# A change to a kernel

A Trainium2 kernel in Tile. Each change is traced through the code before it is run; then its result is given, and at the end why.

## The inputs

From the reference program:

~~~python
D_MODEL = 2048
BATCH = 1
SEQ = 512
DEPTH = 1
MIX_WIDTH = D_MODEL
CONV_WIDTH = MIX_WIDTH // 2
CONV_GROUP = 128
CONV_KSIZE = 3
HEAD_DIM = 128
N_HEADS = (MIX_WIDTH - CONV_WIDTH) // HEAD_DIM
N_KV = 2
GROUP_R = N_HEADS // N_KV
ATTN_WIDTH = N_HEADS * HEAD_DIM
KV_WIDTH = N_KV * HEAD_DIM
CMP_BLOCK = 32
CMP_STRIDE = 16
CMP_HIDDEN = 2 * HEAD_DIM
SEL_BLOCK = 64
SEL_TOP_N = 16
WINDOW = 512
Q_BLOCK = 128
ROPE_THETA = 10000.0
D_FF = -(-8 * D_MODEL // (3 * 256)) * 256
IN_WIDTH = 3 * CONV_WIDTH + ATTN_WIDTH + 6 * KV_WIDTH + 3 * N_HEADS
EPS = 1e-6
NEG_INF = -1e30
FORCE_BONUS = 1e4
kernel_name = 'hymba_conv_nsa_adaln_block'
_drawn_inputs = setup_inputs
def setup_inputs(seed: int = 0) -> dict:
    key = jax.random.key(seed)
    ks = jax.random.split(key, 24)
    f32 = jnp.float32
    L = DEPTH
    def nrm(k, shape, s):
        return jax.random.normal(k, shape, f32) * s
    def gain(k, shape):
        return 1.0 + 0.02 * jax.random.normal(k, shape, f32)
    return {
        'x': nrm(ks[0], (BATCH, SEQ, D_MODEL), 1.0),
        'c': nrm(ks[1], (BATCH, D_MODEL), 1.0),
        'positions': jnp.broadcast_to(jnp.arange(SEQ, dtype=jnp.int32), (BATCH, SEQ)),
        'ada_w': nrm(ks[2], (L, D_MODEL, 6 * D_MODEL), 0.5 * D_MODEL ** -0.5),
        'ada_b': nrm(ks[3], (L, 6 * D_MODEL), 0.01),
        'norm_mix': gain(ks[4], (L, D_MODEL)),
        'norm_ffn': gain(ks[5], (L, D_MODEL)),
        'w_in': nrm(ks[6], (L, D_MODEL, IN_WIDTH), D_MODEL ** -0.5),
        'conv_w': nrm(ks[7], (L, CONV_KSIZE, CONV_WIDTH), CONV_KSIZE ** -0.5),
        'cmp_pe_k': nrm(ks[8], (L, CMP_BLOCK, HEAD_DIM), 0.1),
        'cmp_k_w1': nrm(ks[9], (L, CMP_BLOCK, HEAD_DIM, CMP_HIDDEN), (CMP_BLOCK * HEAD_DIM) ** -0.5),
        'cmp_k_b1': nrm(ks[10], (L, CMP_HIDDEN), 0.01),
        'cmp_k_w2': nrm(ks[11], (L, CMP_HIDDEN, HEAD_DIM), CMP_HIDDEN ** -0.5),
        'cmp_pe_v': nrm(ks[12], (L, CMP_BLOCK, HEAD_DIM), 0.1),
        'cmp_v_w1': nrm(ks[13], (L, CMP_BLOCK, HEAD_DIM, CMP_HIDDEN), (CMP_BLOCK * HEAD_DIM) ** -0.5),
        'cmp_v_b1': nrm(ks[14], (L, CMP_HIDDEN), 0.01),
        'cmp_v_w2': nrm(ks[15], (L, CMP_HIDDEN, HEAD_DIM), CMP_HIDDEN ** -0.5),
        'q_norm': gain(ks[16], (L, HEAD_DIM)),
        'k_norm': gain(ks[17], (L, 3, HEAD_DIM)),
        'out_norm_conv': gain(ks[18], (L, CONV_WIDTH)),
        'out_norm_attn': gain(ks[19], (L, ATTN_WIDTH)),
        'w_out': nrm(ks[20], (L, MIX_WIDTH, D_MODEL), MIX_WIDTH ** -0.5),
        'ffn_w1': nrm(ks[21], (L, D_MODEL, D_FF), D_MODEL ** -0.5),
        'ffn_w3': nrm(ks[22], (L, D_MODEL, D_FF), D_MODEL ** -0.5),
        'ffn_w2': nrm(ks[23], (L, D_FF, D_MODEL), D_FF ** -0.5),
    }
def setup_inputs(seed=0):
    import zlib
    import numpy as np
    out = dict(_drawn_inputs(seed))
    spreads = {}
    factors = {'ada_b': 3.836,
     'norm_mix': 7.184,
     'norm_ffn': 8.0,
     'cmp_pe_k': 8.0,
     'cmp_k_b1': 8.0,
     'cmp_pe_v': 3.921,
     'cmp_v_b1': 64.0,
     'q_norm': 8.0,
     'k_norm': 8.0,
     'out_norm_conv': 24.874,
     'out_norm_attn': 24.633}
    for name, (base, spread) in spreads.items():
        noise = np.random.default_rng([zlib.crc32(name.encode()), seed]).standard_normal(out[name].shape)
        drawn = base * np.exp(spread * noise) if base else spread * noise
        out[name] = __import__('jax').numpy.asarray(drawn.astype(out[name].dtype))
    for name, factor in factors.items():
        out[name] = (out[name] * factor).astype(out[name].dtype)
    return out
~~~

## The kernel

This version passes the check below. Parts that the changes do not touch are left out, as marked.

~~~python
from contextlib import ExitStack
import numpy as np
import concourse.bass as bass
import concourse.tile as tile
from concourse import mybir
from concourse._compat import with_exitstack
F32 = mybir.dt.float32
F32R = mybir.dt.float32r
I32 = mybir.dt.int32
AF = mybir.ActivationFunctionType
ALU = mybir.AluOpType
AX = mybir.AxisListType.X
PSUM = bass.MemoryType.PSUM
P = 128
D = 2048
S = 512
NT = S // P
KC = D // P
HD = 128
NH = 8
NKV = 2
R = NH // NKV
FF = 5632
IN_W = 5656
CMP_BLOCK = 32
CMP_STRIDE = 16
NC_ = (S - CMP_BLOCK) // CMP_STRIDE + 1
NP_ = NKV * NC_
EPS = 1e-6
# ... lines 30 to 36 stand in the diff
ROUND = 1.5 * 2.0 ** 23
PI_IN = 3.1415925
def shape_constants():
    q = np.arange(P)
    ident = np.eye(P, dtype=np.float32)
    causal = np.where(q[None, :] <= q[:, None], 0.0, NEG).astype(np.float32)
    t = np.arange(NT)[None, :, None] * P + q[:, None, None]
    end = np.arange(32)[None, None, :] * CMP_STRIDE + CMP_BLOCK - 1
    seen = (end <= t) & (np.arange(32)[None, None, :] < NC_)
    c01 = seen.astype(np.float32).reshape(P, NT * 32)
    cadd = np.where(seen, 0.0, NEG).astype(np.float32).reshape(P, NT * 32)
    half = np.arange(0, HD, 2, dtype=np.float32) / np.float32(HD)
    inv = (1.0 / (np.float32(10000.0) ** half)).astype(np.float32)
    inv = np.broadcast_to(inv, (P, HD // 2))
    ones = np.ones((P, P), np.float32)
    return np.ascontiguousarray(np.concatenate([ident, ones, causal, cadd, c01, inv], axis=1), np.float32)
CONST_W = 2 * P + 2 * NT * 32 + HD // 2 + P
@with_exitstack
def block_kernel(ctx: ExitStack, tc: tile.TileContext, a: dict, out: bass.AP):
    nc = tc.nc
    w_in, ada_w, w_out = a["w_in"][0], a["ada_w"][0], a["w_out"][0]
    w1, w3, w2 = a["ffn_w1"][0], a["ffn_w3"][0], a["ffn_w2"][0]
    x = a["x"][0]
    def pool(name, bufs=1, stack=ctx, **kw):
        return stack.enter_context(tc.tile_pool(name=name, bufs=bufs, reuse_waits="tile", **kw))
    cp = pool("const")
    def rings(stack, raw, split):
        return (pool("raw", raw, stack=stack), pool("hi", split, stack=stack), pool("lo", split, stack=stack))
    def load_split(ring, src, ko, n, q=nc.sync):
        m = ko * n
        raw = ring[0].tile([P, 1024], F32, tag="raw", name="raw")
        hi = ring[1].tile([P, 1024], F32R, tag="hi", name="whi")
        lo = ring[2].tile([P, 1024], F32R, tag="lo", name="wlo")
        q.dma_start(raw[:, :m].rearrange("p (k n) -> p k n", k=ko), src)
        nc.scalar.copy(hi[:, :m], raw[:, :m])
        nc.vector.tensor_sub(lo[:, :m], raw[:, :m], hi[:, :m].bitcast(F32))
        return tuple(t[:, :m].rearrange("p (k n) -> p k n", k=ko) for t in (hi, lo))
    def mm3(ps, lhs, rhs, first, last):
        nc.tensor.matmul(ps, lhs[0], rhs[1], start=first, stop=False)
        nc.tensor.matmul(ps, lhs[1], rhs[0], start=False, stop=False)
        nc.tensor.matmul(ps, lhs[0], rhs[0], start=False, stop=last)
    def weave(work, side, n):
        due = 0.0
        for _ in work:
            due += n
            while due >= 1:
                next(side, None)
                due -= 1
        for _ in side:
            pass
    def rows(w, k0, ko, c0, n):
        return w[k0 * P:(k0 + ko) * P, c0:c0 + n].rearrange("(k p) n -> p k n", p=P)
    def parts():
        hi = act1.tile([P, S], F32R, tag="ahi", name="ahi")
        lo = act2.tile([P, S], F32R, tag="alo", name="alo")
        return hi, lo
    def rsqrt(dst, ss, width):
        nc.scalar.activation(dst, ss, AF.Sqrt, scale=1.0 / width, bias=eps_t)
        nc.vector.reciprocal(dst, dst)
    ring = rings(ctx, 4, 3)
    accp = pool("acc", 2)
    act1_, act2_ = ExitStack(), ExitStack()
    act1 = pool("act1", KC, stack=act1_)
    act2 = pool("act2", KC, stack=act2_)
    mst = ExitStack()
    mp = pool("masks", 1, stack=mst)
    st0 = ExitStack()
    sp = pool("start", 1, stack=st0)
    cT = cp.tile([P, KC], F32, name="cT")
    nc.sync.dma_start(cT, a["c"].rearrange("b (p k) -> p (b k)", p=P))
    nc.scalar.activation(cT, cT, AF.Silu)
    aring = pool("araw", 8, stack=st0)
    AK = 4
    xts = []
    const = cp.tile([P, 2 * P], F32, name="const")
    masks = mp.tile([P, CONST_W - 2 * P], F32, name="masks")
    nc.scalar.dma_start(const, a["shape_const"][:, 0:2 * P])
    for i in range(NT):
        xt = aring.tile([P, D], F32, tag="araw", name="xt")
        nc.sync.dma_start(xt, x[i * P:(i + 1) * P, :])
        xts.append(xt)
    ident, ones = const[:, 0:P], const[:, P:2 * P]
    causal = masks[:, 0:P]
    cadd = masks[:, P:P + NT * 32].rearrange("p (i n) -> p i n", i=NT)
    c01 = masks[:, P + NT * 32:P + 2 * NT * 32].rearrange("p (i n) -> p i n", i=NT)
    inv = masks[:, P + 2 * NT * 32:P + 2 * NT * 32 + HD // 2]
    eps_t = cp.tile([P, 1], F32, name="eps_t")
    nc.vector.memset(eps_t, EPS)
    ROWS = {"norm_mix": KC, "norm_ffn": KC, "out_norm_conv": 8, "conv_w": 24, "out_norm_attn": 8}
    nrow = sum(ROWS.values())
    NB6 = 6 * KC
    cols = cp.tile([P, nrow], F32, name="cols")
    bcol = cp.tile([P, NB6], F32, name="bcol")
    gsc = cp.tile([P, 2, KC], F32, name="gsc")
    shf = cp.tile([P, 2, KC], F32, name="shf")
    gts = cp.tile([P, NT, 3 * NH], F32, name="gts")
    ada_v = ada_w.rearrange("(p k) n -> p k n", k=KC)
    def ada(ring, width, c0, n, got, bias=False):
        acc = accp.tile([P, 512], F32, tag="acc", name="acc")[:, :n]
        step = min(width // n, KC)
        if bias:
            nc.gpsimd.memset(acc, 0.0)
            nc.sync.dma_start(acc[0:1, :], a["ada_b"][:, c0:c0 + n])
        for k0 in range(0, KC, step):
            raw = ring.tile([P, width], F32, tag="araw", name="araw")
            rv = raw[:, :step * n].rearrange("p (k n) -> p k n", k=step)
            nc.sync.dma_start(rv, ada_v[:, k0:k0 + step, c0:c0 + n])
            for k in range(k0, k0 + step):
                w, s = rv[:, k - k0, :], cT[:, k:k + 1]
                if k == 0 and not bias:
                    nc.vector.tensor_scalar(acc, w, s, None, op0=ALU.mult)
                else:
                    nc.vector.scalar_tensor_tensor(acc, w, s, acc, op0=ALU.mult, op1=ALU.add)
            yield
        got.append(acc)
    def ada_cols(psum_tile, acc, which, m, k0, n):
        ps = psum_tile()
        for c in range(n):
            cs = slice(c * P, (c + 1) * P)
            nc.tensor.transpose(ps[:, cs], acc[:, cs], ident)
        d = (gsc if m else shf)[:, which, k0:k0 + n]
        nc.vector.reduce_sum(d, ps[:, :n * P].rearrange("p (c q) -> p c q", c=n), axis=AX)
        b0 = (which * 3 + m) * KC + k0
        nc.vector.tensor_add(d, d, bcol[:, b0:b0 + n])
        if m:
            g0 = at[("norm_mix", "norm_ffn")[which]] + k0
            nc.vector.scalar_tensor_tensor(d, d, 1.0, cols[:, g0:g0 + n], op0=ALU.add, op1=ALU.mult)
    def quarters(t):
        ps = aux()
        for j in range(4):
            nc.tensor.matmul(ps[32 * j:32 * j + 32, :P], ones[:, 0:32], t[:, j * P:(j + 1) * P], start=True, stop=True,
                             skip_group_check=True)
        return ps[:, :P]
    def row_of(row, t):
        nc.gpsimd.dma_start(row.rearrange("o (j t) -> (o j) t", j=4), t[0:P:32, :P])
    def ada_bcast(row, small, dst, acc):
        nc.scalar.copy(small, quarters(acc))
        row_of(row, small)
        nc.gpsimd.dma_start(dst, row.to_broadcast([P, 512]))
    pp = pool("ps", 4, space=PSUM)
    main = lambda: pp.tile([P, S], F32, tag="main", name="main")
    aux = lambda: pp.tile([P, S], F32, tag="aux", name="aux")
    kvp = ExitStack()
    kp = pool("kvraw", 1, stack=kvp, side="right")
    ksv = kp.tile([P, NT, 512], F32, name="ksv")
# ... lines 182 to 187 stand in the diff
    def x_turned():
        k = 0
        for n in (7,) + (1,) * (KC - 7):
            pss = [(main if c < 4 and n > 1 else aux)() for c in range(n)]
            for i in range(NT):
                for c in range(n):
                    cs = slice((k + c) * P, (k + c + 1) * P)
                    nc.tensor.transpose(pss[c][:, i * P:(i + 1) * P], xts[i][:, cs], ident)
            for c in range(n):
                t = act2.tile([P, S], F32, tag="alo", name="xnT")
                (nc.vector.tensor_copy if (k + c) % 2 else nc.scalar.copy)(t, pss[c])
                xnT.append(t)
            k += n
            yield
    pre = [aring.tile([P, D], F32, tag="araw", name="araw").rearrange("p (k m n) -> p k m n", k=AK, m=2)
           for _ in range(KC // AK)]
    def early_loads():
        for t, raw in enumerate(pre):
            for m in range(2):
                nc.sync.dma_start(raw[:, :, m, :], ada_v[:, t * AK:(t + 1) * AK, m * D:m * D + 2 * P])
    def start_steps(k0, cn):
        an, nq = cn * P, 2 * cn
        acc = accp.tile([P, 512], F32, tag="acc", name="acc")[:, :nq * P]
        if k0 < 2:
            raws = [t[:, :, :, k0 * P:(k0 + 1) * P] for t in pre]
        def load(k):
            raw = aring.tile([P, D], F32, tag="araw", name="araw").rearrange("p (k n) -> p k n", k=AK)
            for m in range(2):
                c0 = m * D + k0 * P
                nc.gpsimd.dma_start(raw[:, :, m * an:(m + 1) * an], ada_v[:, k:k + AK, c0:c0 + an])
            return raw
        own = {0: AK, 1: 2 * AK}.get(k0, KC - (2 * AK if k0 < 10 else AK))
        rest = []
        for k in range(0, KC, AK):
            raw = raws[k // AK] if k0 < 2 else load(k)
            if k < own:
                with tc.issue_after(lows[-1]) if k0 in (1, 2) else ExitStack():
                    for kk in range(AK):
                        w, s = raw[:, kk, :, :] if k0 < 2 else raw[:, kk, :nq * P], cT[:, k + kk:k + kk + 1]
                        to = acc.rearrange("p (m n) -> p m n", m=2) if k0 < 2 else acc
                        if k + kk == 0:
                            nc.vector.tensor_scalar(to, w, s, None, op0=ALU.mult)
                        else:
                            nc.vector.scalar_tensor_tensor(to, w, s, to, op0=ALU.mult, op1=ALU.add)
                yield
            else:
                rest += [(crep[:, k + kk, :], raw[:, kk]) for kk in range(AK)]
        ps = aux()
        rest.append((ones[:, 0:32], acc))
        for r, (lhs, w) in enumerate(rest):
            for j in range(nq):
                nc.tensor.matmul(ps[32 * j:32 * j + 32, :P], lhs,
                                 w[:, j, :] if len(w.shape) == 3 else w[:, j * P:(j + 1) * P], start=r == 0,
                                 stop=r == len(rest) - 1, skip_group_check=True)
        m = 32 * nq
        asb = sp.tile([P, P], F32, tag="asb", name="asb", bufs=2)
        nc.scalar.copy(asb[:m], ps[:m, :P])
        nc.tensor.matmul(ps[:, 256:256 + nq], asb[:m], ident[:m, 0:m:32], start=True, stop=True, skip_group_check=True)
        yield
        for m, d in ((1, gsc), (0, shf)):
            d = d[:, 0, k0:k0 + cn]
            nc.vector.tensor_add(d, ps[:, 256 + m * cn:256 + (m + 1) * cn], bcol[:, m * KC + k0:m * KC + k0 + cn])
            if m:
                g0 = at["norm_mix"] + k0
                nc.vector.scalar_tensor_tensor(d, d, 1.0, cols[:, g0:g0 + cn], op0=ALU.add, op1=ALU.mult)
    vrow = sp.tile([nrow, P], F32, name="vrow")
    brow = sp.tile([NB6, P], F32, name="brow")
    at, r0 = {}, 0
    for name, n in ROWS.items():
        src = a[name].rearrange("l (k p) -> (l k) p", p=P) if name != "conv_w" else \
            a[name][0].rearrange("t (k p) -> (t k) p", p=P)
        nc.scalar.dma_start(vrow[r0:r0 + n, :], src)
        at[name] = r0
        r0 += n
    nc.scalar.dma_start(brow, a["ada_b"].rearrange("l (k p) -> (l k) p", p=P))
    early_loads()
    junk = raw_kv.rearrange("p m g s -> p (m g s)")
    h1, h2 = slice(0, D // 2), slice(D // 2, D)
    q1, q2 = slice(0, 768), slice(768, D)
    warm = sp.tile([P, 1], F32, name="warm")
    nc.scalar.activation(warm, cT[:, 0:1], AF.Square)
    nc.scalar.activation(warm, warm, AF.Sqrt)
    def squares(i):
        sh = sp.tile([P, 2], F32, name=f"sh{i}")
        nc.scalar.activation(junk[:, h1], xts[i][:, h1], AF.Square, accum_out=sh[:, 0:1])
        nc.vector.scalar_tensor_tensor(junk[:, h2], xts[i][:, h2], 1.0, xts[i][:, h2], op0=ALU.mult, op1=ALU.mult,
                                       accum_out=sh[:, 1:2])
        return sh
    def scaled(i, sh):
        ss = sp.tile([P, 1], F32, name=f"ss{i}")
        nc.vector.tensor_add(ss, sh[:, 0:1], sh[:, 1:2])
        rsqrt(ss, ss, D)
        nc.scalar.activation(xts[i][:, q1], xts[i][:, q1], AF.Identity, scale=ss)
        return nc.vector.tensor_scalar(xts[i][:, q2], xts[i][:, q2], ss, None, op0=ALU.mult)
    for i in range(2):
        scaled(i, squares(i))
    sh2, sh3 = squares(2), squares(3)
    scaled(2, sh2)
    normed = scaled(3, sh3).ins
    hT = []
    turned = x_turned()
    next(turned)
    with tc.issue_after(normed):
        for dst, src, n in ((cols, vrow, nrow), (bcol, brow, NB6)):
            ps = aux()
            nc.tensor.transpose(ps[:, :n], src, ident[:n, :n])
            nc.vector.tensor_copy(dst, ps[:, :n])
    ps_kv = [main() for _ in range(4)]
# ... lines 296 to 302 stand in the diff
        for k in range(k0, k0 + n):
            h = raw_kv[:, 0, k % 2, :]
            nc.scalar.activation(h, xnT[k], AF.Identity, scale=gsc[:, 0, k:k + 1], bias=shf[:, 0, k:k + 1])
            hi, lo = parts()
            nc.scalar.copy(hi, h)
            lows.append(nc.vector.tensor_sub(lo, h, hi.bitcast(F32)).ins)
            hT.append((hi, lo))
        w = load_split(ring, rows(w_in, k0, n, CKC, 512), n, 512) if k0 else first[0]
        for c in range(4):
# ... lines 312 to 328 stand in the diff
                for k in ks:
                    mm3(ps, [h[:, tok] for h in hT[k]], [t[:, (k - ks[0]) % 2, :] for t in ws[(k - ks[0]) // 2]],
                        k == ks[0], k == ks[-1])
                if k0 == 0:
                    nc.scalar.copy(dst[:, i, :], ps)
                else:
                    nc.vector.tensor_add(dst[:, i, :], ps, dst[:, i, :])
                yield
    for i, step in enumerate(PLAN):
        weave(start_columns(*step), start_steps(*PLAN[i + 1]) if i + 1 < len(PLAN) else iter(()), 0.7)
    for m in range(2):
# ... lines 340 to 350 stand in the diff
    gad = [dram.tile([1, 512], F32, name=f"gad{n}") for n in range(4)]
    rsd = [dram.tile([1, S], F32, name=f"rsd{c}") for c in range(8)]
    def ffn_part(ring_, width, j):
        got = []
        if j < 8:
            m, j = 1 - j % 2, j // 2
            yield from ada(ring_, width, (3 + m) * D + j * 512, 512, got)
            ada_cols(aux, got[0], 1, m, 4 * j, 4)
        else:
            cs = slice((j - 8) * 512, (j - 7) * 512)
            yield from ada(ring_, width, 5 * D + cs.start, 512, got, bias=True)
            nc.scalar.copy(got[0][:, :P], quarters(got[0]))
            row_of(gfd[:, cs], got[0])
        yield
    def ffn_parts(ring_, width, js):
        for j in js:
            yield from ffn_part(ring_, width, j)
    def beside(work, side, n):
        due = 0.0
        for t, _ in enumerate(work):
            due += n[min(t, len(n) - 1)]
            while due >= 1:
                next(side, None)
                due -= 1
            yield
    qk = ExitStack()
    qp = pool("qkv", 1, stack=qk)
    qT = [qp.tile([P, R, S], F32, name=f"qT{g}") for g in range(NKV)]
    kT = [[qp.tile([P, S], F32, name=f"kT{b}{g}") for g in range(NKV)] for b in range(2)]
    vv = [qp.tile([P, NT, NKV * HD], F32, name=f"vv{b}") for b in range(2)]
    v4 = [qp.tile([P, R * HD], F32, name=f"v4{g}") for g in range(NKV)]
    kcT = qp.tile([P, NKV * 32], F32, name="kcT")
    for g in range(NKV):
        nc.gpsimd.memset(v4[g], 0.0)
    nc.gpsimd.memset(kcT, 0.0)
    rp_ = ExitStack()
    rp = pool("rope", 1, stack=rp_, side="right")
    rt = pool("ropet", 1, stack=rp_, side="right")
    ag_ = ExitStack()
    C, Z = {}, {}
    for name, nt in (("q", NT), ("c", 1), ("s", NT), ("w", NT)):
        C[name] = rp.tile([P, nt, HD], F32, name=f"C{name}")
        Z[name] = rp.tile([P, nt, HD], F32, name=f"Z{name}")
    ag = pool("angle", 1, stack=ag_, side="right")
    posi = ag.tile([P, NT + 1], I32, name="posi")
    nc.vector.memset(posi, 0)
    nc.sync.dma_start(posi[:, 0:NT], a["positions"].rearrange("b (i p) -> p (b i)", p=P),
                      allow_slow_non_contiguous=True)
    ends = a["positions"][:, CMP_BLOCK - 1::CMP_STRIDE].rearrange("b n -> n b")
    for g in range(NKV):
        nc.sync.dma_start(posi[g * NC_:(g + 1) * NC_, NT:NT + 1], ends, allow_slow_non_contiguous=True)
    pos = ag.tile([P, NT + 1], F32, name="pos")
    nc.vector.tensor_copy(pos, posi)
    ang = ag.tile([P, 2, NT + 1, HD // 2], F32, name="ang")
    kk_ = ag.tile([P, 2, NT + 1, HD // 2], F32, name="kk_")
    for i in range(NT + 1):
        nc.vector.tensor_scalar(ang[:, 0, i, :], inv, pos[:, i:i + 1], None, op0=ALU.mult)
    nc.vector.tensor_scalar(kk_[:, 0], ang[:, 0], 1.0 / (2 * np.pi), 0.25, op0=ALU.mult, op1=ALU.add)
    nc.vector.tensor_scalar(kk_[:, 1], ang[:, 0], 1.0 / (2 * np.pi), None, op0=ALU.mult)
    nc.vector.tensor_scalar(kk_, kk_, ROUND, ROUND, op0=ALU.add, op1=ALU.subtract)
    nc.vector.tensor_copy(ang[:, 1], ang[:, 0])
    for part in (PI2_A, PI2_B, PI2_C):
        nc.vector.scalar_tensor_tensor(ang, kk_, -part, ang, op0=ALU.mult, op1=ALU.add)
    nc.vector.tensor_scalar(ang[:, 0], ang[:, 0], np.pi / 2, None, op0=ALU.add)
    nc.vector.tensor_scalar(ang, ang, PI_IN, -PI_IN, op0=ALU.min, op1=ALU.max)
    nc.scalar.activation(ang, ang, AF.Sin)
    gains = ag.tile([P, 4, HD], F32, name="gains")
    nc.sync.dma_start(gains[:, 0, :], a["q_norm"].to_broadcast([P, HD]))
    for m in range(3):
        nc.sync.dma_start(gains[:, 1 + m, :], a["k_norm"][0, m:m + 1, :].to_broadcast([P, HD]))
    for name, m, t0, t1, n in (("q", 0, 0, NT, P), ("c", 1, NT, NT + 1, NP_), ("s", 2, 0, NT, P), ("w", 3, 0, NT, P)):
        f = SCALE if name == "q" else 1.0
        for h in range(2):
            d, e = slice(h * 64, h * 64 + 64), slice(64 - h * 64, 128 - h * 64)
            nt = t1 - t0
            gd = gains[:n, m, None, d].to_broadcast([n, nt, 64])
            ge = gains[:n, m, None, e].to_broadcast([n, nt, 64])
            nc.vector.scalar_tensor_tensor(C[name][:n, :, d], ang[:n, 0, t0:t1, :], f, gd, op0=ALU.mult, op1=ALU.mult)
            nc.vector.scalar_tensor_tensor(Z[name][:n, :, d], ang[:n, 1, t0:t1, :], f * (2 * h - 1), ge,
                                           op0=ALU.mult, op1=ALU.mult)
# ... lines 431 to 453 left out
    def turn_q(g, i, u):
        pt = aux()
        for h in range(R):
            nc.tensor.transpose(pt[:, h * P:(h + 1) * P], u[:, h, :], ident)
        nc.scalar.copy(qT[g][:, :, i * P:(i + 1) * P], pt.rearrange("p (h t) -> p h t", h=R))
    def take_kv(b, i, src):
        turn_kv(b, i, norm_kv(b, i, src))
    def norm_kv(b, i, src):
        nc.scalar.copy(vv[b][:, i, :], src[:, NKV * HD:])
        return normed_rope(src[:, :NKV * HD].rearrange("p (g d) -> p g d", g=NKV), NKV, "sw"[b], i)
    def turn_kv(b, i, u):
        pt = aux()
        for g in range(NKV):
            nc.tensor.transpose(pt[:, g * P:(g + 1) * P], u[:, g, :], ident)
        for g in range(NKV):
            nc.vector.tensor_copy(kT[b][g][:, i * P:(i + 1) * P], pt[:, g * P:(g + 1) * P])
    def token_block(w, c0, lhs, order, pst):
        for j in range(0, KC, 2):
            ws = load_split(ring, rows(w, order[j], 2, c0, 512), 2, 512)
            for i in range(NT):
                for kk in range(2):
                    mm3(pst[i], lhs(order[j] + kk, i), [t[:, kk, :] for t in ws], j + kk == 0, j + kk == KC - 1)
            yield
    def h_tok(k, i):
        return [h[:, i * P:(i + 1) * P] for h in hT[k]]
    HS, HK = S // 2, KC // 2
    every = list(range(KC))
# ... lines 481 to 483 left out
    def compress():
        per = cpool.tile([P, 2, HD], F32, tag="per", name="per")[:CMP_BLOCK]
# ... lines 486 to 489 left out
        for m in range(2):
            pt = aux()
            nc.tensor.transpose(pt[:, :CMP_BLOCK], per[:, m, :], ident[:CMP_BLOCK, :CMP_BLOCK])
            nc.vector.tensor_copy(peT[:, m, :], pt[:, :CMP_BLOCK])
        def blocks(m, l):
            t = cpool.tile([P, 8, NKV, NC_], F32, tag=f"blocks{m}", name=f"blocks{m}", bufs=2)
            h = l // 16 * 16
            for g in range(NKV):
                src = raw_kv[:, m, g, h:h + NC_ * 16].rearrange("p (n r) -> p r n", r=16)[:, l - h:l - h + 8, :]
                nc.vector.tensor_add(t[:, :, g, :], src, peT[:, m, l:l + 8, None].to_broadcast([P, 8, NC_]))
            return t
        ph = aux()
        at_m = (slice(0, NP_), slice(64, 64 + NP_))
        places = [t[:, i:i + 2, :].rearrange("p a (b h) -> p (a b) h", b=2) for t in (ksv, q0) for i in (0, 2)]
        def load_k(l):
            raw = ring[0].tile([P, 1024], F32, tag="raw", name="raw")
            rv = raw.rearrange("p (l h) -> p l h", l=4)
# ... lines 507 to 514 left out
        for l in range(0, CMP_BLOCK, 4):
            if l % 8 == 0:
                bl = [blocks(m, l) for m in range(2)]
            if l == 24:
                late = [cpool.tile([P, 8, NKV, NC_], F32, tag=f"blocks{m}", name="late", bufs=2)
                        .rearrange("p l g n -> p (l g n)") for m in range(2)]
                for m, b1n in enumerate(("cmp_k_b1", "cmp_v_b1")):
                    nc.gpsimd.dma_start(late[0][at_m[m], :256], a[b1n].to_broadcast([NP_, 256]))
                cw2 = [[late[1][:, 0:P], late[1][:, P:2 * P]], [late[1][:, 2 * P:3 * P], late[0][:, 2 * P:3 * P]]]
                for m, w2n in enumerate(("cmp_k_w2", "cmp_v_w2")):
                    for h in range(2):
                        nc.gpsimd.dma_start(cw2[m][h], a[w2n][0, h * P:(h + 1) * P, :])
            yield
# ... lines 528 to 530 left out
            for ll in range(4):
                for m in range(2):
                    nc.tensor.matmul(ph[at_m[m], 0:256], bl[m][:, l % 8 + ll, :, :].rearrange("p g n -> p (g n)"),
                                     rvs[m][:, ll, :], start=l + ll == 0, stop=l + ll == CMP_BLOCK - 1,
                                     skip_group_check=True)
            if l + 16 < CMP_BLOCK:
                vs.append(load_v(l + 16))
# ... lines 538 to 542 left out
        yield
        yield
        yield
        for h in range(2):
            pt = aux()
            nc.tensor.transpose(pt[:, :P], hid[:, h * P:(h + 1) * P], ident)
            for m in range(2):
                nc.vector.tensor_copy(hidT[:, m, h, :], pt[:, at_m[m]])
        pk = aux()
# ... lines 552 to 554 left out
        yield
        pt = aux()
        nc.tensor.transpose(pt[:, :NP_], u[:, 0, :], ident[:NP_, :NP_])
        for g in range(NKV):
            nc.vector.tensor_copy(kcT[:, g * 32:g * 32 + NC_], pt[:, g * NC_:(g + 1) * NC_])
        hrep = cpool.tile([P, 2, HD], F32, tag="per", name="hrep").rearrange("p h (r n) -> p h r n", r=R)
        nc.gpsimd.memset(hrep, 0.0)
        for g in range(NKV):
# ... lines 563 to 565 left out
            pv = aux()
# ... lines 567 to 571 left out
        yield
    def before_attention():
        behind = None
        for i in range(2 * NT):
# ... lines 576 to 582 left out
            yield
        behind()
        yield from compress()
    first_tile = []
    def conv_tile(c, k):
        raw = ring[0].tile([P, 1024], F32, tag="raw", name="raw")
        hi = ring[1].tile([P, 1024], F32R, tag="hi", name="whi")
        lo = ring[2].tile([P, 1024], F32R, tag="lo", name="wlo")
        m = 2 * 3 * P
        src = w_in[k * P:(k + 2) * P, 0:3 * 1024].rearrange("(k p) (b n) -> p k b n", p=P, b=3)
        rv = raw[:, :m].rearrange("p (k b n) -> p k b n", k=2, b=3)
        for kk in range(2):
            nc.sync.dma_start(rv[:, kk], src[:, kk, :, c * P:(c + 1) * P])
        nc.scalar.copy(hi[:, :m], raw[:, :m])
        return hi, lo, nc.vector.tensor_sub(lo[:, :m], raw[:, :m], hi[:, :m].bitcast(F32)).ins
    def token_blocks():
        for c0, take in ((CKW, lambda i, ps: take_kv(1, i, ps)), (CQ + 512, lambda i, ps: take_q(1, i, ps))):
            pst = [main() for _ in range(NT)]
            yield from token_block(w_in, c0, h_tok, every, pst)
            if c0 == CQ + 512:
                first_tile.append(conv_tile(0, 0))
# ... lines 604 to 606 left out
            for i, ps in enumerate(pst):
# ... lines 608 to 620 left out
    for g in range(NKV):
        for b in range(2):
            nc.scalar.copy(khi[g][:, b, :], kT[b][g])
# ... lines 624 to 628 left out
    def attention_steps():
        units = [(g, i) for g in range(NKV) for i in range(NT)]
        plan = [[] for _ in range(R * len(units) + R + 5)]
        for u, (g, i) in enumerate(units):
            o = {}
            t = R * u + 2
            plan[t - 2].append(lambda g=g, i=i, o=o: cmp_products(g, i, o))
            plan[t - 1].append(lambda g=g, i=i, o=o: cmp_scores(g, i, o))
            plan[t].append(lambda g=g, i=i, o=o: cmp_turn(g, i, o))
            plan[t + 1].append(lambda g=g, i=i, o=o: cmp_out(g, i, o))
            for h in range(R):
                s = {}
                if h % 2 == 0:
                    plan[t + h - 1].append(lambda g=g, i=i, h=h, o=o: query_parts(g, i, o, h))
                plan[t + h].append(lambda g=g, i=i, h=h, s=s, o=o: scores(g, i, h, s, o))
                plan[t + h + 1].append(lambda g=g, i=i, h=h, s=s: turn(g, i, h, s))
                plan[t + h + 2].append(lambda g=g, i=i, h=h, s=s, o=o: values(g, i, h, s, o))
            plan[t + R + 2].append(lambda g=g, i=i, o=o: head_norm(g, i, o))
            plan[t + R + 3].append(lambda g=g, i=i, o=o: head_turn(g, i, o))
        for stages in plan:
            for stage in reversed(stages):
                stage()
            yield
    def gates(g, i, h0, n):
        return gts[:, i, :].rearrange("p (h b) -> p h b", b=3)[:, g * R + h0:g * R + h0 + n]
    def queries(g, i, h):
        return qT[g][:, h, i * P:(i + 1) * P]
    def cmp_products(g, i, o):
        pc = aux()
        for h in range(R):
            nc.tensor.matmul(pc[h * 32:(h + 1) * 32, :P], kcT[:, g * 32:(g + 1) * 32], queries(g, i, h),
                             start=True, stop=True, skip_group_check=True)
        o["scT"] = ap_.tile([P, P], F32, tag="scT", name="scT")
        nc.scalar.copy(o["scT"], pc[:, :P])
    def cmp_scores(g, i, o):
        pc = aux()
        nc.tensor.transpose(pc[:, :P], o["scT"], ident)
# ... lines 666 to 669 left out
        nc.vector.reduce_max(mx, sc, axis=AX)
        nc.vector.tensor_sub(sc, sc, mx[:, :, None].to_broadcast([P, R, 32]))
        nc.scalar.activation(sc, sc, AF.Exp)
        nc.vector.reduce_sum(mx, sc, axis=AX)
# ... lines 674 to 677 left out
    def cmp_turn(g, i, o):
        pt = aux()
        nc.tensor.transpose(pt[:, :P], o["sc"].rearrange("p h n -> p (h n)"), ident)
        nc.scalar.copy(o["scT"], pt[:, :P])
    def cmp_out(g, i, o):
        po = aux()
        nc.tensor.matmul(po, o["scT"], v4[g], start=True, stop=True)
        o["o4"] = ap_.tile([P, R, HD], F32, tag="o4", name="o4")
        nc.scalar.copy(o["o4"], po.rearrange("p (h d) -> p h d", h=R))
# ... lines 687 to 695 left out
    def query_parts(g, i, o, h):
        hi, lo = o["q", h // 2] = [ap_.tile([P, 2, P], F32R, tag=t, name=t) for t in ("qhi", "qlo")]
        src = qT[g][:, h:h + 2, i * P:(i + 1) * P]
        nc.scalar.copy(hi, src)
        nc.vector.tensor_sub(lo, src, hi.bitcast(F32))
    def scores(g, i, h, s, o):
# ... lines 702 to 704 left out
        wide, one = both(aux, i)
        b0 = 0
        for w in wide:
            n = w.shape[1]
            mm3(w, [q[:, h % 2, :] for q in o["q", h // 2]], [t[g][:, b0:b0 + n, :L] for t in kp2], True, True)
            b0 += n
        b0 = 0
        for w in wide:
# ... lines 713 to 715 left out
            nc.vector.tensor_reduce(nm[:, b0:b0 + n], w, axis=AX, op=ALU.max, negate=True)
# ... lines 717 to 722 left out
    def turn(g, i, h, s):
        wide, one = both(aux, i)
        for b in range(2):
            for kb in range(i + 1):
                ks = slice(kb * P, (kb + 1) * P)
                nc.tensor.transpose(one[b][:, ks], s["p"][b][:, ks], ident)
        tw, s["pT"] = both(ptile, i)
        for w, t in zip(wide, tw):
            nc.scalar.copy(t, w)
    def values(g, i, h, s, o):
        po = aux()
# ... lines 734 to 748 left out
    def head_turn(g, i, o):
        pt = aux()
        for h in range(R):
            nc.tensor.transpose(pt[:, h * P:(h + 1) * P], o["o4"][:, h, :], ident)
        gain = cols[:, at["out_norm_attn"] + g * R:at["out_norm_attn"] + (g + 1) * R, None].to_broadcast([P, R, P])
        nc.vector.tensor_mul(qT[g][:, :, i * P:(i + 1) * P], pt.rearrange("p (h t) -> p h t", h=R), gain)
    yT = [None] * KC
    def y_parts(ks):
        for k in ks:
            src = qT[(k - 8) // R][:, k % R, :] if k >= 8 else yc[k]
            yT[k] = parts()
            for h, t in enumerate(yT[k]):
                part = src[:, h * HS:(h + 1) * HS]
                nc.scalar.copy(t[:, 0:HS], part)
                nc.vector.tensor_sub(t[:, HS:S], part, t[:, 0:HS].bitcast(F32))
    def conv(c):
        pst = {b: main() for b in (1, 2, 0)}
        m = 2 * 3 * P
        for k in range(0, KC, 2):
# ... lines 768 to 775 left out
            for b in (1, 2, 0):
                for kk in range(2):
                    s = slice((kk * 3 + b) * P, (kk * 3 + b + 1) * P)
                    mm3(pst[b], [hi[:, s], lo[:, s]], hT[k + kk], k + kk == 0, k + kk == KC - 1)
                yield
# ... lines 781 to 783 left out
        nc.scalar.copy(cc, pst[1])
# ... lines 785 to 792 left out
        normed_later.append((c, y, sq))
    normed_later, scaled_later = [], []
    def norm_y():
        for c, y, sq in normed_later:
# ... lines 797 to 802 left out
            scaled_later.append((y, gain, rs))
# ... lines 804 to 808 left out
    def convs():
        for c in range(8):
            yield from conv(c)
# ... lines 812 to 814 left out
        def tile(self, shape, dtype, tag, name):
            free = [kT[0][0], kT[1][0], kT[0][1], kT[1][1], *((yc[7], yc[6]) if self.n < 112 else (v4[0],))]
            self.n += 1
            return free[self.n % len(free)]
    def gates_beside():
        places = Places()
        yield from ffn_parts(places, 512, range(3, 11))
        yield from ada(places, 512, 2 * D, 512, acc_g, bias=True)
# ... lines 823 to 839 left out
    x2T = hp.tile([P, KC, S], F32, name="x2T")
# ... lines 841 to 852 left out
    def x2_turned(n):
        for k in range(4 * n, 4 * n + 4):
            ps = aux()
            for i in range(NT):
                nc.tensor.transpose(ps[:, i * P:(i + 1) * P], x2s[n][:, i, (k % 4) * P:(k % 4 + 1) * P], ident)
            nc.scalar.activation(x2T[:, k, :], ps, AF.Identity, scale=gsc[:, 1, k:k + 1])
    def x2_half_turned(h):
        for k0 in (12, 14):
            ps = aux()
# ... lines 862 to 873 left out
    def after_taken(side):
        while True:
# ... lines 876 to 878 left out
            yield
    def beside_block(n, ga):
# ... lines 881 to 884 left out
        for t, _ in enumerate(after_taken(side)):
# ... lines 886 to 893 left out
            yield
# ... lines 895 to 906 left out
    def norm_half(h):
        if not norm:
            norm["rb"] = aux()
        rb = norm["rb"]
        cs = slice(h * HS, (h + 1) * HS)
        for i in (2 * h, 2 * h + 1):
            dg = norm[i] = tp.tile([P, P], F32, tag="dg", name="dg")
            r2 = tp.tile([P, 1], F32, tag="r2", name="r2")
            nc.vector.reduce_sum(r2, ss2[:, i, :], axis=AX)
            rsqrt(r2, r2, D)
            nc.vector.tensor_scalar(dg, ident, r2, None, op0=ALU.mult)
            nc.tensor.matmul(rb[:, i * P:(i + 1) * P], ones, dg, start=True, stop=True)
        nc.scalar.copy(rbs[:, cs], rb[:, cs])
# ... lines 920 to 922 left out
    def modulated(h, k0, n):
# ... lines 924 to 928 left out
        for k in range(k0, k0 + n):
            if h:
                one = hC[p][:, k % HK, :]
            else:
                one = act1.tile([P, S], F32R, tag="ahi", name=f"hC{p}")
                hC.setdefault(p, []).append(one)
            src, sh = x2T[:, k, cs], shf[:, 1, k:k + 1]
            nc.scalar.activation(one[:, 0:HS], src, AF.Identity, bias=sh)
            last = nc.vector.scalar_tensor_tensor(one[:, HS:S], src, sh, one[:, 0:HS].bitcast(F32), op0=ALU.add,
# ... lines 938 to 945 left out
    def h_parts(p, src, k0, n):
        hi, lo = hC[p][:, k0:k0 + n, 0:HS], hC[p][:, k0:k0 + n, HS:S]
        nc.scalar.copy(hi, src)
        nc.vector.tensor_sub(lo, src, hi.bitcast(F32))
    def last_block_steps(order, pst, first_half):
        c0, kept = 3 * 512, {}
        for j in range(0, KC, 2):
            rg = (ring[0], keep, keep) if j == HK else ring
            ws = load_split(rg, rows(w_out, order[j], 2, c0, 512), 2, 512)
            if j >= HK:
                kept[j] = ws
            for i in range(NT if j < HK else 2):
                for kk in range(2):
                    mm3(pst[i], y_tok(order[j] + kk, i), [t[:, kk, :] for t in ws], j + kk == 0, j + kk == KC - 1)
            yield
        residual(3, ga, pst, range(2))
        js = list(range(HK + 2, KC, 2)) + [HK]
        for j in js:
            if j == js[2]:
                first_half()
            for i in range(2, NT):
                for kk in range(2):
                    mm3(pst[i], y_tok(order[j] + kk, i), [t[:, kk, :] for t in kept[j]], False, j == HK and kk == 1)
            yield
# ... lines 970 to 1001 left out
    def blocks(u):
        b = {}
        pl = zone[1] if u in zoned else ring[0]
        for name in (11, "t", 22, 12, 21):
            pl_, tag = (t2p, "t2") if name == "t" else (pl, "raw")
# ... lines 1007 to 1011 left out
    def block(u, q):
        return rows(w1 if q % 10 == 1 else w3, 0 if q < 20 else HK, HK, u * P, P)
    hi_ins = [None]
    def w_hi(t):
        hi = ring[1].tile([P, HK * P], F32R, tag="hi", name="whi")
        hi_ins[-1] = nc.scalar.copy(hi, t).ins
        return hi
    lo_ins = [None]
    def w_lo(t, hi):
        lo = ring[2].tile([P, HK * P], F32R, tag="lo", name="wlo")
        lo_ins[-1] = nc.vector.tensor_sub(lo, t, hi.bitcast(F32)).ins
        return lo
    def product(ps, wt, p, first, last):
        ks = [slice(k * P, (k + 1) * P) for k in range(HK)]
        for k in range(HK):
            nc.tensor.matmul(ps, wt[0][:, ks[k]], hc(p, k), start=first and k == 0, stop=False, skip_group_check=True)
        for k in range(HK):
            nc.tensor.matmul(ps[:, HS:], wt[1][:, ks[k]], hc(p, k)[:, 0:HS], start=False, stop=last and k == HK - 1,
                             skip_group_check=True)
# ... lines 1031 to 1033 left out
    def take(to, ps):
        nc.scalar.copy(to, ps[:, 0:HS])
# ... lines 1036 to 1065 left out
    def plain_steps():
# ... lines 1067 to 1069 left out
        def make(u, q, w, j):
            o = os[u]
            def load():
                t = o["b"][q] = ring[0].tile([P, HK * P], F32, tag="raw", name="raw")
# ... lines 1074 to 1076 left out
            def one(s, i):
                if j == 0:
                    o[w, i] = (main, aux)[w]()
                product(o[w, i], (s["hi"], s["lo"]), 1 + 2 * i + j, j == 0, j == 1)
            def mm(s):
                one(s, 0)
                if j == 0 and len(three) < 3:
                    three.append((one, s))
# ... lines 1085 to 1103 left out
    def strassen_steps(u):
# ... lines 1105 to 1135 left out
        def make(p, q, total, bank, first, last):
            def mm(s):
                if first:
                    o[bank] = (main if bank == "x" else aux)()
                product(o[bank], (s["hi"], s["lo"]), p, first, last)
# ... lines 1141 to 1163 left out
    for u in range(PLAIN, NU):
# ... lines 1165 to 1168 left out
        if late:
            order.append(late)
# ... lines 1171 to 1201 left out
    for n, s in enumerate(order):
# ... lines 1203 to 1245 left out
    def a_parts_(b, p):
# ... lines 1247 to 1266 left out
        A_["first"] = nc.scalar.copy(hi[:, :n], src).ins
        A_["last"] = nc.vector.tensor_sub(lo[:, :n], src, hi[:, :n].bitcast(F32)).ins
        A_[b, p] = hi, lo
    def w_load(b, p, j):
# ... lines 1271 to 1273 left out
        def place():
            W["n"] = W.get("n", -1) + 1
            m = W["n"] % 10
            pl, tag = (ring[0], "raw") if m < 4 else (t2p, "t2") if m < 6 else (wz, "w")
# ... lines 1278 to 1301 left out
    def w_split(b, p, j):
# ... lines 1303 to 1305 left out
        lo = ring[2].tile([P, HN], F32R, tag="lo", name="wlo")
        W["last"] = nc.vector.tensor_sub(lo, t, hi.bitcast(F32)).ins
        W[b, p, j] = hi, lo
    def banks(b, p):
        pools = (main, aux) if b % 2 == 0 else (aux, main)
        return {5: "y", 3: "y", 2: "z"}.get(p, "x"), pools[p in (5, 3, 2)]
    def multiply(b, p, js, done=None):
# ... lines 1313 to 1317 left out
        if (b, p, js) == (0, 1, [0]):
            hi, lo = W[b, p, 0]
            for m, (x_, w) in enumerate(((ahi, lo), (ahi, hi), (alo, hi))):
                for t in range(2):
                    for c in range(2):
                        nc.tensor.matmul(ps[2 * t + c], x_[:, 0, t * P:(t + 1) * P], w[:, c * 512:(c + 1) * 512],
                                         start=m == 0, stop=False, skip_group_check=True)
            return
        for t in range(2):
            tok = slice(t * P, (t + 1) * P)
            for c in range(2):
                cs = slice(c * 512, (c + 1) * 512)
                for j in js:
                    hi, lo = W[b, p, j]
                    for m, (x_, w) in enumerate(((ahi, lo), (alo, hi), (ahi, hi))):
                        nc.tensor.matmul(ps[2 * t + c], x_[:, j, tok], w[:, cs],
                                         start=m == 0 and j == 0 and p in (1, 5, 2),
                                         stop=m == 2 and j == GS[b] - 1 and p in (3, 2, 4), skip_group_check=True)
                if done:
                    done(t, c)
    def evict(b, p):
# ... lines 1339 to 1342 left out
        for t in range(2):
            for h in range(2):
# ... lines 1345 to 1347 left out
                if b == 0 and p in (2, 5, 6, 4):
                    nc.scalar.copy(y, ps)
                else:
                    nc.vector.tensor_add(y, ps, y)
            if last and p in (3, 7, 2):
                due.append((2 * r + t, c))
# ... lines 1354 to 1401 left out
    with tc.issue_after(A_["last"]), tc.issue_after(A_["first"]), tc.issue_after(W["last"]), tc.issue_after(W["hi"]):
# ... lines 1403 to 1405 left out
    for n, (b, p, j) in enumerate(units):
# ... lines 1407 to 1421 left out
                gf = krp.tile([P, GM, S], F32, tag="k0", name="k0").rearrange("p j s -> p (j s)")[:, :D]
# ... lines 1423 to 1442 left out
INS = ["x", "c", "positions", "ada_w", "ada_b", "norm_mix", "norm_ffn", "w_in", "conv_w", "cmp_pe_k", "cmp_k_w1",
# ... lines 1444 to 1460 left out
~~~

## The check

Each version is built for the chip and then run in the instruction-level simulator with its race detector on. The run must end, and the outputs must be finite and agree with the reference within bounds. A version can fail by a data race, a semaphore race, a deadlock, NaN or inf, wrong values, a read of memory that it has not written, or a refusal by the build. The simulator fills memory that was never written with NaN and refuses most reads of bytes that still belong to an earlier tile. Tile gives a tile its slot at its first write; tiles of one tag take their slots in the order in which the code first writes them, while other ready work may be reordered; a deadlock over slots is found when the kernel is built.

## Change 1, to the kernel above

~~~diff
--- before.py
+++ after.py
@@ -30,7 +30,7 @@
 NEG = -1e30
 SCALE = HD ** -0.5
 CQ, CKC, CVC, CKS, CKW = 3072, 4096, 4352, 4608, 5120
-CGL = IN_W - P
+CGL = IN_W - 32
 PI2_A = 6.28125
 PI2_B = float(np.float32(np.floor((2 * np.pi - PI2_A) * 2.0 ** 20) / 2.0 ** 20))
 PI2_C = float(np.float32(2 * np.pi - PI2_A - PI2_B))
@@ -182,6 +182,8 @@
     q0 = kp.tile([P, NT, 512], F32, name="q0")
     raw_kv = kp.tile([P, 2, NKV, S], F32, name="raw_kv")
     PLAN = [(0, 1), (1, 1)] + [(k, 2) for k in range(2, KC, 2)]
+    glw = sp.tile([P, KC, 32], F32, name="glw")
+    gsum = sp.tile([P, 32], F32, name="gsum")
     crep = sp.tile([P, KC, 32], F32, name="crep")
     nc.vector.tensor_copy(crep, cT[:, :, None].to_broadcast([P, KC, 32]))
     xnT = []
@@ -296,7 +298,10 @@
     ps_gl = aux()
     lows = []
     steps = start_steps(*PLAN[0])
-    first = [load_split(ring, rows(w_in, 0, 1, c0, n), 1, n) for c0, n in ((CKC, 512), (CGL, P), (CKS, 512), (CQ, 512))]
+    first = [load_split(ring, rows(w_in, 0, 1, c0, n), 1, n) for c0, n in ((CKC, 512), (CKS, 512), (CQ, 512))]
+    nc.scalar.dma_start(glw, w_in[:, CGL:].rearrange("(k p) n -> p k n", p=P))
+    nc.vector.reduce_sum(gsum, ident.rearrange("p (j c) -> p c j", j=4), axis=AX)
+    glh = []
     nc.sync.dma_start(masks, a["shape_const"][:, 2 * P:])
     weave(steps, turned, 3.0)
     def start_columns(k0, n):
@@ -312,17 +317,25 @@
             for kk in range(n):
                 mm3(ps_kv[c], [t[:, kk, c * P:(c + 1) * P] for t in w], hT[k0 + kk], k0 + kk == 0, k0 + kk == KC - 1)
             yield
-        w = load_split(ring, rows(w_in, k0, n, CGL, P), n, P) if k0 else first[1]
-        for kk in range(n):
-            mm3(ps_gl, [t[:, kk, :] for t in w], hT[k0 + kk], k0 + kk == 0, k0 + kk == KC - 1)
-        yield
+        if (k0 + n) % 4 == 0:
+            if not glh:
+                for name in ("glhi", "gllo"):
+                    glh.append(sp.tile([P, KC, 32], F32R, name=name))
+                nc.scalar.copy(glh[0], glw)
+                nc.vector.tensor_sub(glh[1], glw, glh[0].bitcast(F32))
+            for m, (w, h) in enumerate(((0, 1), (1, 0), (0, 0))):
+                for j in range(4):
+                    k = k0 + n - 4 + j
+                    nc.tensor.matmul(ps_gl[32 * j:32 * j + 32, :], glh[w][:, k, :], hT[k][h], start=k < 4 and m == 0,
+                                     stop=k >= KC - 4 and m == 2, skip_group_check=True)
+            yield
         for c0, dst, ends in ((CKS, ksv, (0, 1, 2, 4, 8, 12, 16)), (CQ, q0, (0, 1, 2, 6, 10, 14, 16))):
             if k0 + n not in ends:
                 continue
             ks = range(ends[ends.index(k0 + n) - 1], k0 + n)
             m = min(len(ks), 2)
             ws = [load_split(ring, rows(w_in, k, m, c0, 512), m, 512) for k in ks[::2]] if k0 else \
-                [first[2 if c0 == CKS else 3]]
+                [first[1 if c0 == CKS else 2]]
             for i in range(NT):
                 ps = aux()
                 tok = slice(i * P, (i + 1) * P)
@@ -340,11 +353,12 @@
         for g in range(NKV):
             (nc.vector.tensor_copy if g else nc.scalar.copy)(raw_kv[:, m, g, :], ps_kv[m * NKV + g])
     gl = accp.tile([P, S], F32, tag="acc", name="acc")
-    nc.scalar.activation(gl[96:P, :], ps_gl[96:P, :], AF.Sigmoid)
+    nc.scalar.copy(gl, ps_gl)
+    pt = aux()
     for i in range(NT):
-        pt = aux()
-        nc.tensor.transpose(pt[:, 0:32], gl[96:P, i * P:(i + 1) * P], ident[96:P, 96:P])
-        nc.vector.tensor_copy(gts[:, i, :], pt[:, 8:32])
+        nc.tensor.matmul(pt[:, 32 * i:32 * i + 32], gl[:, i * P:(i + 1) * P], gsum, start=True, stop=True,
+                         skip_group_check=True)
+    nc.scalar.activation(gts, pt[:, :NT * 32].rearrange("p (i n) -> p i n", i=NT)[:, :, 8:32], AF.Sigmoid)
     st0.close()
     dram = ctx.enter_context(tc.tile_pool(name="spill", bufs=1, space=bass.MemoryType.DRAM))
     gfd = dram.tile([1, D], F32, name="gfd")
~~~

### Trace

1. The diff, hunk by hunk.
 - `CGL` goes from `IN_W - P` = 5528 to `IN_W - 32` = 5624.
 - `sp` gains `glw` [128,16,32] and `gsum` [128,32], both F32.
 - `first` drops its CGL entry. A scalar-queue DMA fills `glw`, a `reduce_sum` fills `gsum`, and `glh = []` is added.
 - The per-step `mm3` into `ps_gl` becomes, on some steps, twelve matmuls into four 32-partition slices. Two F32R tiles `glhi` and `gllo` are made in `sp`. The `first` indices become 1 and 2.
 - The gate tail: a copy of `ps_gl` into `gl`, four matmuls against `gsum` into one `pt`, and one Sigmoid into `gts`.

2. Column indices. The gates are the last 3·8 = 24 of 5656 columns. Formerly row 104 of 128 was column 5632. Now row 8 of 32 is 5624+8 = 5632. The slice `8:32` therefore takes the same 24 columns, and `rows` and the new DMA both map row k·128+p to (p,k).

3. Does the four-way grouping cover every k once? PLAN gives `k0 + n` = 1, 2, 4, 6, 8, 10, 12, 14, 16. The test `(k0 + n) % 4 == 0` holds at 4, 8, 12 and 16. At 4, `k = k0 + n - 4 + j` is 0..3, at 12 it is 8..11, and at 16 it is 12..15. `hT` has had k0+n entries appended by then, and its 16-deep pools keep them for `h_tok` later. All sixteen are covered.

4. Do the starts in one bank destroy partial sums? For k<4 the m=0 matmul of each j starts. Its output is partitions 32j to 32j+31, exactly one quadrant. The Trainium skill's page "PSUM — Partial Sum Buffer" says that a first matmul clears the bank only over the quadrants it writes. The quadrants are independent, so the starts of j=1..3 leave j=0's bits alone. Later trips (k≥4) have start False and accumulate. The last trip stops at m=2. The values are sound by this rule.

5. Are the products right? (w,h) = (0,1), (1,0), (0,0) is hi·lo, lo·hi, hi·hi, the same three as `mm3`. Each lhs is [128,32], each rhs [128,512], and each output [32,512], one bank wide.

6. Who writes `glw`, `glhi` and `gllo` before their reads? The DMA writes all of `glw`. `nc.scalar.copy(glh[0], glw)` and the subtraction write all of both halves at k0+n=4. Tile orders these through tile dependencies. No unwritten bytes are read.

7. The gate tail. `gsum[p,c]` sums `ident[p,32j+c]` over j, so it is 1 where p mod 32 = c. The matmul for i gives, at token t, the sum of the four quadrants' row c, in columns 32i..32i+31. The four groups of `pt` each finish in one matmul on disjoint columns. A start clears bits and not data, so the earlier columns survive. `gl` is written on all 128 partitions before the matmuls. Sigmoid now follows the summation, as it must. `gts` is [128,4,24] and the input view is [128,4,24].

8. Indices of `first`. With three entries, 0 is CKC, 1 is CKS and 2 is CQ. `first[1 if c0 == CKS else 2]` matches. The ring order of the three loads matches their uses, and at three hi slots it is no tighter than four loads were.

9. SBUF space while `st0` is open. Every pool then live is printed, so bytes per partition can be summed for the old version.
 - raw 4·4096 = 16384; hi 3·4096 = 12288; lo 12288; together 40960.
 - acc 2·2048 = 4096, running total 45056.
 - act1 16·2048 = 32768 and act2 32768, running total 110592.
 - masks: CONST_W = 256+256+64+128 = 704, less 256 is 448 floats = 1792, running total 112384.
 - const pool: cT 64, const 1024, eps_t 32 padded, cols 72·4 = 288, bcol 384, gsc 128, shf 128, gts 384; together 2432, running total 114816.
 - araw 8·8192 = 65536, running total 180352.
 - start: crep 2048, vrow 512, brow 512, warm 32, four sh 128, four ss 128, asb 2·512 = 1024; together 4384, running total 184736.
 - kvraw: ksv 8192, q0 8192, raw_kv 8192; together 24576, running total 209312.

10. The limit. The Trainium skill's page "SBUF — State Buffer" gives 224 KiB active less 16 KiB of DMA-descriptor scratch, about 208 KiB, that is 212992 bytes. The old version leaves 3680 bytes, consistent with its passing.

11. The growth. `glw` 16·32·4 = 2048, `gsum` 128, `glhi` 2048, `gllo` 2048: 6272 bytes. Can they share slots? Each has its own name in a `bufs=1` pool, just as `sh0` and `sh1` need separate slots, so each has its own space. The new total is 209312 + 6272 = 215584, which is 2592 over 212992.

12. Does anything shrink? The removed CGL splits used ring slots of fixed [P,1024] size, so the ring is as large as before. `araw` still needs 8 (four x tiles and four `pre` tiles). `kvraw` sits on the right side but shares the same partition bytes. `st0.close()` comes only after the gate tail, and `kvp` is live throughout. Nothing offsets the growth. That `glh` is created late does not help, since `start` remains open with `araw` and the rest at that time.

13. Another operand question: the new matmuls are F32R with outputs at partitions 32, 64 and 96. Other printed column-tiled matmuls (`quarters`, `start_steps`, `cmp_products`) take F32. The PSUM page remarks that float32r matmuls force col_grp to 0xf, while clearing still follows written quadrants. Whether a forced column group is accepted at a nonzero column tile is not stated there. This stays an open risk, also at build.

14. Weighing. The indices, accumulation flags, coverage and gate arithmetic close as correct. The space sum exceeds the usable bytes on every schedule and is met before anything runs. The forecast is a build refusal for lack of SBUF in the start phase, with the F32R column tiles as a lesser risk. The remaining doubt is the exact budget, since 208 KiB is given as approximate.

Verdict before the run: the build refuses it (chance of passing: 21 in 100).

### Result

The version was refused by the build.

~~~text
ValueError: Not enough space for pool "kvraw" with 24 kb per partition, max_allocated=0 in MemoryType.SB. There was 21.3125 kb per partition left
  Pool allocated at kernel.py:61
  line 1472, in kernel: block_kernel(tc, args, out)
~~~

## Trying a fix

Step 11 found this: "kvraw" needs 24 KiB, 21.3125 remain, so 2752 bytes lack against the step's 2592. `glw`, `glhi` and `gllo` stay resident at 2048 bytes each. Splitting each group's four blocks through `ring` needs none of them.

~~~diff
--- before.py
+++ after.py
@@ -183,5 +183,4 @@
     raw_kv = kp.tile([P, 2, NKV, S], F32, name="raw_kv")
     PLAN = [(0, 1), (1, 1)] + [(k, 2) for k in range(2, KC, 2)]
-    glw = sp.tile([P, KC, 32], F32, name="glw")
     gsum = sp.tile([P, 32], F32, name="gsum")
     crep = sp.tile([P, KC, 32], F32, name="crep")
@@ -300,7 +299,5 @@
     steps = start_steps(*PLAN[0])
     first = [load_split(ring, rows(w_in, 0, 1, c0, n), 1, n) for c0, n in ((CKC, 512), (CKS, 512), (CQ, 512))]
-    nc.scalar.dma_start(glw, w_in[:, CGL:].rearrange("(k p) n -> p k n", p=P))
     nc.vector.reduce_sum(gsum, ident.rearrange("p (j c) -> p c j", j=4), axis=AX)
-    glh = []
     nc.sync.dma_start(masks, a["shape_const"][:, 2 * P:])
     weave(steps, turned, 3.0)
@@ -319,13 +316,9 @@
             yield
         if (k0 + n) % 4 == 0:
-            if not glh:
-                for name in ("glhi", "gllo"):
-                    glh.append(sp.tile([P, KC, 32], F32R, name=name))
-                nc.scalar.copy(glh[0], glw)
-                nc.vector.tensor_sub(glh[1], glw, glh[0].bitcast(F32))
+            glh = load_split(ring, rows(w_in, k0 + n - 4, 4, CGL, 32), 4, 32)
             for m, (w, h) in enumerate(((0, 1), (1, 0), (0, 0))):
                 for j in range(4):
                     k = k0 + n - 4 + j
-                    nc.tensor.matmul(ps_gl[32 * j:32 * j + 32, :], glh[w][:, k, :], hT[k][h], start=k < 4 and m == 0,
+                    nc.tensor.matmul(ps_gl[32 * j:32 * j + 32, :], glh[w][:, j, :], hT[k][h], start=k < 4 and m == 0,
                                      stop=k >= KC - 4 and m == 2, skip_group_check=True)
             yield
~~~

Removing three tiles frees 6144 bytes against 2752 needed; only `gsum` remains extra. Each grouped load takes one slot per ring and is consumed before the next loads, in the old gate load's place, so a slot deadlock is unlikely. The four loads cover k = 0 to 15 once. The main hidden risk is F32R output at partitions 32, 64 and 96, which the build refusal had kept untested. Chance of passing: 77 in 100.

The patched version was refused by the build.

~~~text
DOES NOT COMPILE: (Matmult: I-650)Source Kernel "kernel:"File "kernel.py",line 322 [INTERNAL_ERROR] [NCC_IXCG864] ISA check failed
 6# 0x00005569A9BE659B in bin/walrus_driver
[cut]
~~~

### A second try, on top of the first

The first fault is gone: the message no longer names "kvraw", and a second refusal that it hid now shows. Recounted after the first patch, "line 322" is the matmul into `ps_gl[32 * j:32 * j + 32, :]`; the message says only "ISA check failed". Its operands are F32R, and three of its four outputs start at partitions 32, 64 and 96. Step 13 flagged this: the Trainium skill's page "PSUM — Partial Sum Buffer" says that float32r matmuls force col_grp=0xf, all four column groups, which likely clashes with a 32-column tile. The printed F32 matmuls in `quarters`, `start_steps` and `cmp_products` use such tiles and build. The repair must give these matmuls F32 operands. Viewing the existing halves as F32 keeps the four quadrants and the three products.

~~~diff
--- before.py
+++ after.py
@@ -320,6 +320,6 @@
                 for j in range(4):
                     k = k0 + n - 4 + j
-                    nc.tensor.matmul(ps_gl[32 * j:32 * j + 32, :], glh[w][:, j, :], hT[k][h], start=k < 4 and m == 0,
-                                     stop=k >= KC - 4 and m == 2, skip_group_check=True)
+                    nc.tensor.matmul(ps_gl[32 * j:32 * j + 32, :], glh[w][:, j, :].bitcast(F32), hT[k][h].bitcast(F32),
+                                     start=k < 4 and m == 0, stop=k >= KC - 4 and m == 2, skip_group_check=True)
             yield
         for c0, dst, ends in ((CKS, ksv, (0, 1, 2, 4, 8, 12, 16)), (CQ, q0, (0, 1, 2, 6, 10, 14, 16))):
~~~

F32 matmuls with 32-column stationary operands at the same four output positions already build in `start_steps`. `bitcast(F32)` is already applied to F32R tiles and slices, changes no bytes and needs no space. The three products and the start and stop flags stay as they were. The remaining risk is a fault after code generation, in the gate tail or the simulator run, which two build refusals have kept unseen; traced values and coverage make that moderate. Chance of passing: 86 in 100.

The patched version passed the check.

The run confirms the repair in the check (the patched version was not run on a chip). Between the tries only the operand dtype and its bitcasts changed, so that step was tested alone. It cures both faults, giving up the single gate load, the resident split and F32R gate products. "The repair must give these matmuls F32 operands" is too strong: the F32R `mm3(ps_gl, ...)` before the change, 128 columns from partition 0, also built.

## Why change 1 failed

Pools open at one time must fit SBUF together. The rule comes from the first refusal; `sp` is a `bufs=1` pool that stays open until `st0.close()`, so tiles written late in it count too. `glw` and `gsum` alone add 2176 bytes, less than the shortage. If the build had not counted the two late split tiles, the kernel before the change would have been 576 bytes over, yet it builds. With all four counted, the kernel before the change had 3520 bytes to spare, which protected it; the patched version adds `gsum` alone and leaves 3392 by the same sum.

The second rule is borne out by the runs: the build takes all of these 32-column products with F32 operands and refuses their line with F32R. The message does not say which of the four output positions it refused. The forced column group is the likely reason; the runs do not isolate it. Before the change the gate product had 128 output columns from partition 0, which needs every column group anyway.

On a chip. The build refuses this version, so no program exists and nothing reaches a chip.

The trace in hindsight. The forecast was right. Steps 9 to 12 decided it, and step 13 named as an open risk what the build refused once the space sufficed; step 14 weighed it as the lesser one, yet it refused the kernel by itself.

Step 10, "The old version leaves 3680 bytes": 3520 by the message and the growth of step 11. Step 11, "which is 2592 over 212992": the shortage is 2752. Both are off by the same 160 bytes, and the message does not show whether these lie in the sum of step 9 or in the limit. The claim of step 9, "Every pool then live is printed", holds for the pools, but not for all that may be in them: `const` and other pools stay open past the start phase, into left-out lines that may add tiles, so its total rested partly on unseen lines.

The patched version keeps the three products of step 5, the quadrant starts of step 4 and the `gsum` tail of step 7, and its pass bears them out in the simulator.

To carry over. When a change adds tiles under new names or tags to a pool that stays open beside other large pools, add each one's bytes per partition, times its `bufs`, to the sum of the live pools, late-written tiles included. Credit nothing for a removed use of a ring whose slot size is fixed. When a matmul is narrowed to 32-column tiles, check its operand dtype too: here F32 built and F32R did not.
